# A change to a kernel

A Trainium2 kernel in raw Bass. Each change is traced through the code before it is run; then its result is given, and at the end why.

## The inputs

From the reference program:

~~~python
D_MODEL = 1024
BATCH = 1
SEQ = 512
DEPTH = 1
SB_HEADS = 16
SB_HEAD_DIM = 64
SB_WIDTH = SB_HEADS * SB_HEAD_DIM
RET_HEADS = 4
RET_QK_DIM = 256
RET_V_DIM = 2 * RET_QK_DIM
RET_QK_WIDTH = RET_HEADS * RET_QK_DIM
RET_V_WIDTH = RET_HEADS * RET_V_DIM
N_BRANCH = 2
BLOCK = 128
D_FF = -(-8 * D_MODEL // (3 * 256)) * 256
ROPE_BASE = 10000.0
EPS = 1e-6
N_MOD = 6
IN_SPLITS = (SB_WIDTH, 2 * SB_WIDTH, 3 * SB_WIDTH,
             3 * SB_WIDTH + RET_QK_WIDTH,
             3 * SB_WIDTH + 2 * RET_QK_WIDTH,
             3 * SB_WIDTH + 2 * RET_QK_WIDTH + RET_V_WIDTH,
             3 * SB_WIDTH + 2 * RET_QK_WIDTH + 2 * RET_V_WIDTH)
IN_WIDTH = 3 * SB_WIDTH + 2 * RET_QK_WIDTH + 2 * RET_V_WIDTH + N_BRANCH * D_MODEL
MEM_LEN = 256
MIX_WIDTH = D_MODEL
GDN_HEADS = 4
GDN_HEAD_DIM = 128
GDN_WIDTH = GDN_HEADS * GDN_HEAD_DIM
CFM_WIDTH = MIX_WIDTH - GDN_WIDTH
GDN_SHORT_CONV = 4
CHUNK = 64
CFM_KERNEL = 31
XATTN_HEADS = 4
D_FF_2 = 2816
FFN_CONV = 3
def setup_inputs(seed=0):
    out = dict(first_inputs(seed))
    for name, value in second_inputs(seed + 1).items():
        if name != "x":
            out[name + "_2"] = value
    return out
def setup_inputs(seed=0):
    import zlib
    import numpy as np
    out = dict(_drawn_inputs(seed))
    spreads = {}
    factors = {'g_norm1': 3.233,
     'b_branch': 8.0,
     'g_norm2': 3.221,
     'cfm_ln_b_2': 4.643,
     'ffn_conv_b_2': 3.966,
     'cfm_dw_b_2': 2.728}
    for name, (base, spread) in spreads.items():
        noise = np.random.default_rng([zlib.crc32(name.encode()), seed]).standard_normal(out[name].shape)
        drawn = base * np.exp(spread * noise) if base else spread * noise
        out[name] = jnp.asarray(drawn.astype(out[name].dtype))
    for name, factor in factors.items():
        out[name] = (out[name] * factor).astype(out[name].dtype)
    return out
~~~

## The kernel

This version passes the check below. Parts that the changes do not touch are left out, as marked.

~~~python
from contextlib import ExitStack, contextmanager
import numpy as np
import concourse.bass as bass
from concourse import mybir
F32 = mybir.dt.float32
F32R = mybir.dt.float32r
BF16 = mybir.dt.bfloat16
ALU = mybir.AluOpType
ACT = mybir.ActivationFunctionType
AX = mybir.AxisListType
P = 128
D = 1024
KT = D // P
T = 512
NB = T // P
# ... lines 16 to 23 left out
RET_VT = 4
D_FF = 2816
FT = D_FF // P
# ... lines 27 to 29 left out
GDN_H = 4
CONV_G = 4
CONV_C = 31
CONV_F = 3
# ... lines 34 to 61 left out
    def own(self, ins):
        ins.then_inc(self.sem, 1)
        self.at = self.at + 1
        self.eng.wait_ge(self.sem, self.at.val())
    def next(self, n=1):
        self.at = self.at + n
        self.eng.wait_ge(self.sem, self.at.val())
# ... lines 69 to 86 left out
TILES = [
    ("first", 188), ("gdn_in", 25), ("mix_out", 8), ("kv", 8), ("xq", 8), ("x_val", 8), ("xo", 4),
# ... lines 89 to 108 left out
SMALL = [("ones", P), ("ident", P), ("neg_tri", P), ("keep", P), ("tri", P)]
SM0, N_SMALL = starts(SMALL)
def shape_tables():
# ... lines 112 to 120 left out
    small = np.concatenate([
        np.ones((P, P)), s == t,
# ... lines 123 to 127 left out
    halves = np.concatenate([-1.0 * ((ti % 2 == 1) & (si == ti - 1)) if l == 0 else 1.0 * ((si % 2 == 1) & (ti == si - 1))
                             for l, (si, ti) in enumerate(zip(*b))], axis=1)
    return big, small, halves.astype(mybir.dt.np(BF16))
def build_program(nc, dram):
    ctx = ExitStack()
    with ctx:
# ... lines 134 to 152 left out
        small = fixed("small", (P, N_SMALL))
# ... lines 154 to 157 left out
        eps = fixed("eps", (P, 2))
# ... lines 159 to 166 left out
        rcol = fixed("rcol", (P, 32))
# ... lines 168 to 210 left out
        (qkvf, sgate, cfin, cfy, gb, gbt, egr, kb, kdec, bt, dect, xt3, gcols), _ = overlay(
            over, ("qkvf", (P, 12, T), F32), ("sgate", (P, GDN_H, T), F32), ("cfin", (P, CFM_T, T + CONV_C - 1), F32),
            ("cfy", (P, CFM_T, T), F32), ("gb", (P, T), F32), ("gbt", (P, NB, 36), F32), ("egr", (P, GDN_H, T), F32),
            ("kb", (P, GDN_H * T), F32), ("kdec", (P, GDN_H * T), F32), ("bt", (P, NB, T), F32), ("dect", (P, NB, T), F32),
# ... lines 215 to 242 left out
        aux = ctx.enter_context(nc.psum_tensor("aux", [P, 6 * T], F32))
# ... lines 244 to 252 left out
        S = {n: sem(n) for n in (
# ... lines 254 to 258 left out
            "hs_ready", "hrecip_ready", "tap_ready", "tap_used", "normed", "norm_hi", "x_ready",
# ... lines 260 to 265 left out
            "logits_ready", "scaled", "tap_made", "conv_ready", "kvq_ready", "gsq_ready", "gstat_done", "groot_ready", "k_normed", "q_normed",
            "cfin_ready", "gc_row", "egr_ready", "gc_masked", "dec_ready", "beta_row", "kb_ready",
            "kk_done", "xt_ready", "x_turned", "x_first", "kv_turned", "kv_token", "zz_done", "zs_ready",
            "xz_done", "x_upd", "x_new", "qk_done", "at_ready", "wt_done", "nwt_ready", "vnew_done", "vnew_ready", "o_done",
            "o_ready", "s_done", "s_ready", "qe_ready", "cf_pool", "cf_dve", "cfsum_done", "cfc_ready", "cfsq_ready",
            "cfn_ready", "osq_ready", "ostat_done", "on_ready", "gdn_over",
# ... lines 272 to 279 left out
        def _(sp_):
            def load(u):
# ... lines 282 to 284 left out
                if u.i is None:
                    src = dram["weights"][u.c]
                else:
                    src = dram["weights"][bass.ds(u.val(), 1), :, :].rearrange("a p n -> (a p) n")
                sp_.dma_start(raw[s][:], src).then_inc(raw_loaded[s], 16)
            sp_.dma_start(cols[:], dram["cols"]).then_inc(S["consts_loaded"], 16)
            sp_.dma_start(small[:], dram["small"]).then_inc(S["consts_loaded"], 16)
# ... lines 292 to 300 left out
            def load_units(first, end):
                with sp_.Fori(0, (end - first) // 4) as i:
                    for j in range(4):
                        load(At(first + j, i, 4))
# ... lines 305 to 331 left out
        def _(pool):
# ... lines 333 to 349 left out
            def split_units(first, end):
                with pool.Fori(0, (end - first) // RING) as i:
                    for j in range(RING):
                        split_lo(At(first + j, i, RING))
            split_units(0, U0["gdn_in"])
            def next_phase(first, end):
                for j in range(AHEAD):
                    split_lo(At(first + j))
                add_squares()
                split_lo(At(first + AHEAD))
                split_units(first + RING, end)
# ... lines 361 to 382 left out
            for j in range(AHEAD):
                split_lo(At(U0["kv"] + j))
            for k in range(KT):
                split_lo(At(U0["kv"] + AHEAD + k))
                if k:
                    add_square(k - 1)
            split_lo(At(U0["kv"] + AHEAD + KT))
            add_square(KT - 1)
            split_units(U0["kv"] + AHEAD + KT + 1, U0["up"])
            next_phase(U0["up"], NU)
        @block.scalar
        def _(act):
            step = Count(act, S["act_step"])
            own = {n: Count(act, S[n]) for n in S}
            def f(out, in_, func=ACT.Copy, **kw):
                return nc.scalar.activation(out, in_, func, **kw)
            def split_hi(u):
                if u.i is None and u.c >= NU:
                    return
                s = u.slot(RING)
                act.wait_ge(raw_loaded[s], (u.div(RING).val() + 1) * 16)
                if u.i is not None or u.c >= RING:
                    act.wait_ge(unit_used, (u + (1 - RING)).val())
                f(w_hi[s][:], raw[s][:]).then_inc(hi_ready, 1)
# ... lines 407 to 412 stand in the diff
                    own["norm_hi"].own(f(x_hi[:, k, :], tn[:, k % 2, :], ACT.Identity,
                                         bias=mod[:, shift * KT + k:shift * KT + k + 1]))
            def square_tile(k):
                if k >= 3:
                    own["rsq_used"].next()
                own["rsq_ready"].own(f(tn[:, k % 2, :] if k else sqacc[:], resid[:, k, :], ACT.Square))
            def scaled_tile(k, gain):
                own["res_ready"].next()
                own["norm_hi"].own(f(x_hi[:, k, :], resid[:, k, :], scale=gain[:, k:k + 1]))
                square_tile(k)
                if k == KT - 1:
                    own["rsq_used"].next(2)
            def scaled_hi(gain):
                for k in range(KT):
                    scaled_tile(k, gain)
            def residual_squares():
                for k in range(KT):
                    own["res_ready"].next()
                    square_tile(k)
                own["rsq_used"].next(2)
            def normed_hi():
                for k in range(KT):
                    own["normed"].next()
                    own["norm_hi"].own(f(x_hi[:, k, :], tn[:, k % 2, :]))
# ... lines 437 to 447 left out
            for half in range(2):
# ... lines 449 to 451 left out
                for b in range(NB):
                    bk = (4 * half + b) % 6
                    own["v_ready"].own(f(v_sb[:, b, half * T:(half + 1) * T], aux[:, bk * T:(bk + 1) * T]))
            nc.scalar.preload_act_table_set("natural_log_exp_and_others")
            u, t = At(U0["sb_qk"]), At(0)
            def qk_tile(u, t, dst, scale):
                split_hi(u + AHEAD)
                act.wait_ge(unit_used, (u + 1).val())
                own["qk_hi_ready"].own(f(dst[:], bank(t), scale=scale))
            qk_tile(u, At(0), qt_hi, SC)
            qk_tile(u + 1, At(1), kt_hi, 1.0)
            def pair(p):
                u, t = At(U0["sb_qk"] + 2 + 3 * p), At(2 if p == 0 else 1 + 4 * p)
                def exp(h):
                    own["z_ready"].next()
                    step.own(f(sp[h][:], aux[:, 3 * T * h:3 * T * h + TRI], ACT.Abs))
                    step.own(f(sp[h][:], sp[h][:], ACT.Exp, scale=-1.0))
                def log(h):
                    own["log_ready"].own(f(sp[h][:], sp[h][:], ACT.Ln, bias=1.0))
# ... lines 471 to 473 left out
                def probability(h):
                    own["log_a_ready"].next()
                    own["prob_ready"].own(f(prob[h][:], aux[:, 3 * T * h:3 * T * h + TRI], ACT.Exp))
# ... lines 477 to 495 left out
                step.own(f(gates[:, p, :], bank(t), ACT.Identity, bias=cols[:, C0["b_branch"] + p:C0["b_branch"] + p + 1]))
# ... lines 497 to 538 left out
            with loop(act, 2, [(own["gate_ready"], 4), (own["merged_f"], 4), (own["merged_hi"], 4)]) as i:
                for n in range(4):
# ... lines 541 to 543 left out
                    own["gate_ready"].own(f(gate_t[:, n % 2, :], bank(At(n)), ACT.Sigmoid,
                                            bias=cols[:, bass.ds(i * 4 + (C0["b_branch"] + KT + n), 1)]))
# ... lines 546 to 566 left out
            for j in range(24):
                split_hi(At(U0["ff_out"] + j + AHEAD))
                if j == 8:
                    own["nega_ready"].own(f(nega[0:GDN_H, 0:1], cols[0:GDN_H, C0["a_log"]:C0["a_log"] + 1], ACT.Exp))
                    nc.scalar.preload_act_table_set("sqrt_and_others")
                if j in next_hi:
                    k = next_hi[j]
                    own["res_ready"].next()
                    own["norm_hi"].own(f(x_hi[:, k, :], resid[:, k, :], scale=gain1[:, k:k + 1]))
            f(sqt[:], resid[:, KT - 1, :], ACT.Square).then_inc(S["sq_ready"], 1)
            own["stat_ready"].next()
            step.own(f(rcol[:, 0:NB], rs[:, 1:2 * NB:2], ACT.Sqrt, scale=1.0 / D, bias=eps[:, 1:2]))
            own["root_ready"].own(f(rcol[:, NB:2 * NB], rs[:, 0:2 * NB:2], ACT.Sqrt, scale=1.0 / D, bias=eps[:, 0:1]))
# ... lines 580 to 586 left out
            def cfm_taps(m):
                for _ in range(min(m, len(taps))):
# ... lines 589 to 592 left out
                    if j == 0:
                        own["tap_ready"].own(f(cfy[:, n, :], x, ACT.Identity, scale=w,
                                               bias=cols[:, C0["cfm_b"] + n:C0["cfm_b"] + n + 1]))
# ... lines 596 to 598 left out
                    own["tap_ready"].own(f(product(made[0]), x, scale=w))
# ... lines 600 to 604 left out
            step.own(f(abx[0:GDN_H, :], logits[0:GDN_H, :], ACT.Identity, bias=dt))
            step.own(f(abt[0:GDN_H, :], logits[0:GDN_H, :], ACT.Abs, bias=dt))
            step.own(f(abt[0:GDN_H, :], abt[0:GDN_H, :], ACT.Exp, scale=-1.0))
            own["ab_ready"].own(f(abt[0:GDN_H, :], abt[0:GDN_H, :], ACT.Ln, bias=1.0))
            def cfm_gate(n):
                split_hi(g0 + CFM + 2 * n + AHEAD)
                own["logits_ready"].next()
                own["gate_ready"].own(f(gate_t[:, n % 2, :], gate_t[:, n % 2, :], ACT.Sigmoid))
                split_hi(g0 + CFM + 2 * n + 1 + AHEAD)
                if n >= 2:
                    cfm_taps(2)
            def row_exps(c):
                own["gc_row"].next()
                own["egr_ready"].own(f(egr[:, :, c * P:(c + 1) * P],
                                       aux[:, c * T:(c + 1) * T].rearrange("p (h n) -> p h n", h=GDN_H), ACT.Exp))
            def decays(c):
                own["gc_masked"].next()
                for h in range(GDN_H):
                    ins = f(dect[:, c, h * P:(h + 1) * P], aux[:, c * T + h * P:c * T + (h + 1) * P], ACT.Exp,
                            bias=ngc[:, c * 4 + h:c * 4 + h + 1])
                    (step if h < 3 else own["dec_ready"]).own(ins)
            for n in range(3):
                cfm_gate(n)
            own["gc_done"].next()
            own["egc_ready"].own(f(egc[:], aux[:, 5 * T:5 * T + 16], ACT.Exp))
            for c in range(NB):
                row_exps(c)
            cfm_taps(2)
            own["gc_seen"].next()
            for c in range(NB):
# ... lines 635 to 643 stand in the diff
                own["scaled"].next()
                last = C0["gdn_conv"] + (k + 1) * CONV_G - 1
                own["tap_made"].own(f(y, bank(t), scale=cols[:, last:last + 1]))
                cfm_taps(EARLY_POOL)
                own["conv_ready"].next()
                own["kvq_ready"].own(f(y, y, ACT.Silu))
# ... lines 650 to 663 stand in the diff
                own["x_first"].own(f(xm[:, c, :], aux[:, c * T:(c + 1) * T]))
            assert made[0] <= LATE_TAPS
            for j in range(25, 28):
                split_hi(g0 + j + AHEAD)
                cfm_taps(1)
            for n in range((LEVELS - 1) * NB):
                cfm_taps(1 + n % 2)
                if n < (LEVELS - 2) * NB:
                    own["x_turned"].next()
                    own["x_new"].own(f(xt[n % NB], aux[:, (4 + n % 2) * T:(5 + n % 2) * T]))
            def w_turned(c):
                own["wt_done"].next()
                own["nwt_ready"].own(f(solve[:, c % 2, :], aux[:, 0:T], scale=-1.0))
            for c in range(NB):
                own["vnew_done"].next()
                own["vnew_ready"].own(f(solve[:, 2 + c % 2, :], aux[:, T:2 * T]))
                if c + 1 < NB:
                    w_turned(c + 1)
                cfm_taps(1)
                own["o_done"].next()
                own["o_ready"].own(f(vf[:, :, c * P:(c + 1) * P],
                                     aux[:, 3 * T:4 * T].rearrange("p (h n) -> p h n", h=GDN_H)))
                cfm_taps(2)
            own["osq_ready"].own(f(kdec[:], flat(vf), ACT.Square))
            cfm_taps(len(taps))
            own["ostat_done"].next()
            own["groot_ready"].own(f(rcol[:, 0:16], aux[:, 4 * T:4 * T + 16], ACT.Sqrt, bias=eps[:, 0:1], scale=1.0 / P))
# ... lines 691 to 697 left out
            for k in range(CFM_T):
                own["cfn_ready"].next()
                step.own(f(cfy[:, k, :], cfy[:, k, :], ACT.Silu, bias=cols[:, C0["ln_b"] + k:C0["ln_b"] + k + 1]))
# ... lines 701 to 707 left out
            own["memroot_ready"].own(f(rcol[:, 0:2], aux[:, 4 * T:4 * T + 2], ACT.Sqrt, scale=1.0 / D, bias=eps[:, 0:1]))
# ... lines 709 to 723 left out
            for half in range(2):
# ... lines 725 to 731 left out
                for b in range(2):
                    bk = 2 * half + b
                    own["vm_ready"].own(f(vm[:, b, half * T:(half + 1) * T], aux[:, bk * T:(bk + 1) * T]))
            XSC = (KT // XH * P) ** -0.5
            def exps(h):
                own["xmax_ready"].next()
                for t in range(NB):
                    ins = f(px[:, h % 2, t, :], aux[:, (h % 2) * 2 * T + t * MEM:(h % 2) * 2 * T + (t + 1) * MEM], ACT.Exp,
                            scale=XSC, bias=xcols[:, h % 2, 0, t:t + 1], accum_out=xcols[:, h % 2, 1, t:t + 1])
# ... lines 741 to 774 left out
            with loop(act, FT // 2, [(own["conv0_ready"], 4), (own["conv2_ready"], 4), (own["silu2_ready"], 2),
                                     (own["hidden_f"], 2), (own["hidden_hi"], 2)]) as i:
                def first_tap(n, m):
# ... lines 778 to 782 left out
                    own["conv0_ready"].own(f(tn[:, m, :], bank(t), ACT.Identity, scale=w, bias=b))
# ... lines 784 to 795 left out
        def _(dve):
# ... lines 797 to 808 left out
            def evict(dst, t, end=None):
                (end or step).own(V.tensor_tensor(dst, bank(t), rs_sb, ALU.mult))
                free(t)
            dve.wait_ge(S["consts_loaded"], 48)
            sm = {n: small[:, SM0[n]:SM0[n] + P] for n, _ in SMALL}
            ready = own["consts_ready"]
            step.own(V.memset(eps[:, 0:1], EPS))
            ready.own(V.memset(eps[:, 1:2], EPS * EPS))
            ready.own(V.tensor_copy(negtri_r[:], sm["neg_tri"]))
            ready.own(V.tensor_scalar(negone_r[:], sm["ones"], -1.0, None, ALU.mult))
# ... lines 819 to 821 left out
            def ada(w, dst, k):
                c = c_act[:, k:k + 1]
                if k == 0:
                    return V.tensor_scalar(dst[:], w, c, None, ALU.mult)
                return V.scalar_tensor_tensor(dst[:], w, c, dst[:], ALU.mult, ALU.add)
            def invert():
                own["root_ready"].next()
                own["recip_ready"].own(V.reciprocal(rcol[:, 0:NB], rcol[:, 0:NB]))
# ... lines 830 to 863 left out
            def qk_low(t, hi, lo, scale):
                own["qk_hi_ready"].next()
                own["qk_ready"].own(V.scalar_tensor_tensor(lo[:], bank(t), scale, hi[:].bitcast(F32), ALU.mult, ALU.subtract))
                free(t)
            def pair(p):
# ... lines 869 to 872 left out
                def keep(h):
                    for n, (part, width) in enumerate(((sp[h][:, 0:2 * T], T), (sp[h][:, TRI_AT[3]:TRI], P))):
# ... lines 875 to 912 left out
            def rotate(u, dst):
                a, b = bank(At(0)), bank(At(1))
                dve.wait_ge(unit_used, (u + 1).val())
                step.own(V.tensor_tensor(dst[:, 0, :], a, cos, ALU.mult))
                step.own(V.tensor_tensor(dst[:, 1, :], a, sin, ALU.mult))
# ... lines 918 to 920 left out
                step.own(V.tensor_tensor(dst[:, 0, :], dst[:, 0, :], sqt[:], ALU.subtract))
                step.own(V.tensor_tensor(sqt[:], b, cos, ALU.mult))
                free(At(1))
                own["qk_rot"].own(V.tensor_tensor(dst[:, 1, :], dst[:, 1, :], sqt[:], ALU.add))
            def square(src, first, last):
                end = own["sq_ready"] if last else step
                if first:
                    end.own(V.tensor_tensor(sqacc[:], src, src, ALU.mult))
                else:
                    step.own(V.tensor_tensor(sqt[:], src, src, ALU.mult))
# ... lines 931 to 1043 left out
            own["recip_ready"].own(V.reciprocal(rcol[:, 0:2 * NB], rcol[:, 0:2 * NB]))
# ... lines 1045 to 1117 left out
                evict(gate_t[:, n % 2, :], t, own["logits_ready"])
                for k in range(2 * n, 2 * n + 2):
                    final_norm(k)
                if n == 1:
                    own["gb_turned"].next()
                    own["gbt_ready"].own(V.tensor_copy(
                        gbt[:], aux[:, 5 * T:6 * T].rearrange("p (c n) -> p c n", c=NB)[:, :, 0:36]))
                if n == 0:
                    own["ab_ready"].next()
                    step.own(V.scalar_tensor_tensor(abx[0:GDN_H, :], abx[0:GDN_H, :], 0.0, abt[0:GDN_H, :], ALU.max, ALU.add))
                    own["gb_ready"].own(V.tensor_scalar(gb[0:GDN_H, :], abx[0:GDN_H, :], nega[0:GDN_H, 0:1], None, ALU.mult))
                if n >= 2:
                    cfm_taps(2)
                dve.wait_ge(unit_used, U0["gdn_in"] + CFM + 2 * n + 2)
                step.own(V.tensor_tensor(bank(t + 1), bank(t + 1), rs_sb, ALU.mult))
                own["gate_ready"].next()
                own["cfin_ready"].own(V.tensor_tensor(cfin[:, n, CONV_C - 1:], bank(t + 1), gate_t[:, n % 2, :], ALU.mult))
                free(t + 1)
            cfm_tile(0)
            cfm_tile(1)
            cfm_tile(2)
            own["egc_ready"].next()
            own["gc_seen"].own(V.tensor_scalar(ngc[:], aux[:, 5 * T:5 * T + 16], -1.0, None, ALU.mult))
            step.own(V.tensor_tensor(bg.rearrange("p (c h) -> p c h", c=NB), gbt[:, :, 32:36],
                                     egc.rearrange("p (c h) -> p c h", c=NB), ALU.mult))
# ... lines 1143 to 1151 stand in the diff
                own["kb_ready"].own(V.tensor_tensor(kb[:].rearrange("p (h n) -> p h n", h=GDN_H)[:, :, c * P:(c + 1) * P],
                                                    kf[:, :, c * P:(c + 1) * P], heads(aux[:, b * T:(b + 1) * T]), ALU.mult))
            def lower(c):
                b = 2 + c
                own["kk_done"].next()
                own["dec_ready"].next()
                step.own(V.tensor_tensor(bt[:, c, :], aux[:, b * T:(b + 1) * T], dect[:, c, :], ALU.mult))
                if c == 0:
                    dve.wait_ge(S["tap_used"], TN_TAPS)
                step.own(V.tensor_tensor(heads(xt[c]), heads(bt[:, c, :]), repeat(halves[:, 0, :]), ALU.mult))
                own["xt_ready"].own(V.tensor_tensor(heads(xt[c]), repeat(sm["ident"]), heads(xt[c]), ALU.add))
            def beta_v(c):
                b = 2 + c
                own["kv_turned"].next()
                own["kv_token"].own(V.tensor_tensor(vf[:, :, c * P:(c + 1) * P], heads(aux[:, b * T:(b + 1) * T]),
                                                    spread(gbt[:, c, 32:36]), ALU.mult))
            def token_k(c):
                b, cc = 2 + c % 2, slice(c * T, (c + 1) * T)
                own["kv_turned"].next()
                k = heads(aux[:, b * T:(b + 1) * T])
                step.own(V.tensor_tensor(heads(kb[:, cc]), k, spread(bg[:, c * 4:c * 4 + 4]), ALU.mult))
                own["kv_token"].own(V.tensor_tensor(heads(kdec[:, cc]), k,
                                                    heads(dect[:, c, :])[:, :, P - 1:P].broadcast_to([P, GDN_H, P]),
                                                    ALU.mult))
            def conv_tile(k):
                t, y = t0 + KVQ + k, qkvf[:, k, :]
                dve.wait_ge(unit_used, U0["gdn_in"] + KVQ + k + 1)
                own["scaled"].own(V.tensor_tensor(bank(t), bank(t), rs_sb, ALU.mult))
                cfm_taps(1)
                own["tap_made"].next()
                for d in range(1, CONV_G):
                    w = param("gdn_conv", k * CONV_G + CONV_G - 1 - d)
                    ins = V.scalar_tensor_tensor(y[:, d:], bank(t)[:, 0:T - d], w, y[:, d:], ALU.mult, ALU.add)
                    (step if d < CONV_G - 1 else own["conv_ready"]).own(ins)
                free(t)
            for k in range(GDN_H):
# ... lines 1188 to 1196 stand in the diff
            beta_k(1)
            conv_tile(7)
            beta_k(2)
            beta_k(3)
            lower(0)
            conv_tile(8)
            lower(1)
            cfm_taps(1)
            conv_tile(9)
            lower(2)
            beta_v(0)
            beta_v(1)
            conv_tile(10)
            lower(3)
            cfm_taps(1)
            conv_tile(11)
            beta_v(2)
            beta_v(3)
            def gate_tile(n):
# ... lines 1216 to 1229 stand in the diff
            norm_q(0)
            token_k(2)
            token_k(3)
            gate_tile(2)
            norm_q(1)
            step.own(V.tensor_copy(egl.rearrange("p (c h) -> p h c", c=NB), egr[:, :, P - 1:T:P]))
            gate_tile(3)
            def keep_halves(n):
                own["zz_done"].next()
                own["zs_ready"].own(V.tensor_tensor(heads(solve[:, n % 2, :]), heads(aux[:, (n % 2) * T:(n % 2 + 1) * T]),
                                                    repeat(halves[:, 1 + n // NB, :]), ALU.mult))
            n_solve = (LEVELS - 1) * NB
            keep_halves(0)
            for n in range(n_solve):
                if n + 1 < n_solve:
                    keep_halves(n + 1)
                if n in (3, 7, 11, 15):
                    query_decay(n // 4)
                elif n % 2 == 0:
                    cfm_taps(1)
                own["xz_done"].next()
                c, b = n % NB, n % 2
                if n < n_solve - NB:
                    own["x_upd"].own(V.tensor_tensor(xm[:, c, :], xm[:, c, :], aux[:, (2 + b) * T:(3 + b) * T], ALU.subtract))
# ... lines 1254 to 1275 left out
            own["groot_ready"].next()
            own["hrecip_ready"].own(V.reciprocal(rcol[:, 0:16], rcol[:, 0:16]))
# ... lines 1278 to 1282 left out
            def low(k, src):
                own["norm_hi"].next()
                own["x_ready"].own(V.tensor_tensor(x_lo[:, k, :], src, x_hi[:, k, :].bitcast(F32), ALU.subtract))
            own["hs_ready"].next()
# ... lines 1287 to 1303 left out
            def sublayer_tile(t, dst):
                step.own(V.tensor_copy(dst, bank(t)))
                free(t)
                sublayer_sums(dst)
            def sublayer_sums(dst):
                step.own(V.tensor_tensor(sqt[:], dst, dst, ALU.mult))
# ... lines 1310 to 1314 left out
            for n in range(KT):
                dve.wait_ge(unit_used, U0["mix_out"] + n + 1)
                sublayer_tile(At(T0["mix_out"] + n), yv[:, n, :])
                if n == 3:
                    own["memroot_ready"].next()
                    own["hrecip_ready"].own(V.reciprocal(rcol[:, 0:2], rcol[:, 0:2]))
                elif n == 4:
                    own["hs_ready"].next()
# ... lines 1323 to 1342 left out
            def normalize(h):
                own["px_ready"].next()
                step.own(V.reciprocal(xcols[:, h % 2, 1, :], xcols[:, h % 2, 1, :]))
# ... lines 1346 to 1385 left out
            with loop(dve, FT // 2, [(step, 4), (own["conv0_ready"], 4), (own["conv2_ready"], 4),
                                     (own["silu2_ready"], 2), (own["hidden_f"], 2), (own["hidden_hi"], 2),
                                     (own["hidden"], 2)]) as i:
                for n in range(2):
                    for m in range(2):
                        t = At(T0["up"] + 2 * n + m, i, 4)
                        own["conv0_ready"].next()
                        for d in range(1, CONV_F):
                            at_ = i * (4 * CONV_F) + (C0["ff_conv"] + (2 * n + m) * CONV_F + CONV_F - 1 - d)
                            w, y = cols[:, bass.ds(at_, 1)], tn[:, m, d:]
# ... lines 1396 to 1418 left out
        def _(pe):
            own = {n: Count(pe, S[n]) for n in S}
            M = nc.tensor.matmul
            ones = small[:, SM0["ones"]:SM0["ones"] + P]
            ident = small[:, SM0["ident"]:SM0["ident"] + P]
# ... lines 1424 to 1429 left out
            def three(out, a_hi, a_lo, b_hi, b_lo, first, last):
                M(out, a_hi, b_hi, start=first, stop=False)
                M(out, a_hi, b_lo, start=False, stop=False)
                return M(out, a_lo, b_hi, start=False, stop=last)
            def wt(w, k):
                return w[:, k * P:(k + 1) * P]
            def pair_tiles(u, t, hi, lo, ready):
# ... lines 1437 to 1439 left out
                for k in range(KT):
                    ready.next()
                    for j, (wh, wl) in enumerate(w):
# ... lines 1443 to 1460 left out
            def token_tiles(u, banks, hi=x_hi, lo=x_lo, ready=None):
                for j in range(4):
                    wh, wl = weights(u + j)
                    for kk in range(2):
# ... lines 1465 to 1467 left out
                        for b, bk in enumerate(banks):
                            m = three(aux[:, bk * T:(bk + 1) * T],
# ... lines 1470 to 1472 left out
            def column_sums(at_, sources, blocks=NB):
                for k, src in enumerate(sources):
                    for b in range(blocks):
                        m = M(aux[:, at_ + b:at_ + b + 1], src[:, b * P:(b + 1) * P], ones[:, 0:1],
                              start=k == 0 and b == 0, stop=k == len(sources) - 1, skip_group_check=True)
                return m
            def spread(at_, col, blocks=NB):
                for b in range(blocks):
                    m = M(aux[:, at_ + b * P:at_ + (b + 1) * P], rcol[:, col + b:col + b + 1].broadcast_to([P, P]), ident,
# ... lines 1482 to 1493 left out
            def modulation(src, m=0):
                for n in range(KT):
                    at_ = 4 * T + m * KT + n
                    ins = M(aux[:, at_:at_ + 1], src[:, n * P:(n + 1) * P], ones[:, 0:1], start=True, stop=True)
# ... lines 1498 to 1513 left out
            def values(t):
                wait_bank(t)
                own["vp_ready"].next()
                for j in range(NB):
                    a, w = TRI_AT[j], TRI_W[j]
                    for h in range(2):
                        r = slice(h * SB_DIM, (h + 1) * SB_DIM)
                        m = M(bank(t)[r, j * P:T], vp[:, j, r], prob[h][:, a:a + w], start=j == 0, stop=j == NB - 1)
                m.then_inc(S["tile_done"], 1)
            def log_a(h):
                own["sp_split"].next()
                for j in TRI_ORDER:
                    a, w = TRI_AT[j], TRI_W[j]
                    for part in (sp_hi[h], sp_lo[h]):
                        M(zp[h][:, a:a + w], negtri_r[:], part[:, a:a + w], start=False, stop=False, skip_group_check=True)
                        for l in range(j + 1, NB):
                            b, v = TRI_AT[l], TRI_W[l]
                            M(zp[h][:, a + w - v:a + w], negone_r[:], part[:, b:b + v],
                              start=False, stop=False, skip_group_check=True)
                    m = M(zp[h][:, a:a + P], ident_b[:], mask_b[:], start=False, stop=True, skip_group_check=True)
                m.then_inc(S["log_a_ready"], 1)
            def scores():
                for j in TRI_ORDER:
                    a, w = TRI_AT[j], TRI_W[j]
                    for n, (k, q) in enumerate(((kt_hi, qt_hi), (kt_hi, qt_lo), (kt_lo, qt_hi))):
                        for h in range(2):
                            r = slice(h * SB_DIM, (h + 1) * SB_DIM)
                            m = M(zp[h][:, a:a + w], k[r, j * P:(j + 1) * P], q[r, j * P:T], start=n == 0 and j != 3,
                                  stop=n == 2, skip_group_check=True)
                m.then_inc(S["z_ready"], 2)
            def gate_half(u, t, first):
                if first:
                    wait_bank(t)
                wh, wl = weights(u)
                for k in range(0, KT // 2) if first else range(KT // 2, KT):
                    m = three(bank(t), wt(wh, k), wt(wl, k), x_hi[:, k, :], x_lo[:, k, :], k == 0, k == KT - 1)
                if not first:
# ... lines 1551 to 1581 left out
            with loop(pe, RET_H, [(own["qk_rot"], 2), (own["rv_ready"], 4), (own["rsc_ready"], 1), (own["sq_ready"], 1), (own["recip_ready"], 1),
# ... lines 1583 to 1590 left out
                for j in TRI_ORDER:
                    a, w = TRI_AT[j], TRI_W[j]
                    for k in range(RET_QT):
                        m = M(aux[:, a:a + w], rk[:, k, j * P:(j + 1) * P], rq[:, k, j * P:T],
# ... lines 1595 to 1598 left out
                for e in range(RET_VT):
                    t = t0 + 6 + e
                    wait_bank(t)
                    for j in range(NB):
                        a, w = TRI_AT[j], TRI_W[j]
                        m = M(bank(t)[:, j * P:T], rv[:, j, e * P:(e + 1) * P], rsc[:, a:a + w],
# ... lines 1605 to 1612 left out
                def project(n, e):
                    wh, wl = weights(u0 + 12 + n // 2)
                    at_, t = (n % 2) * RET_VT + e, t0 + 12 + n
                    m = three(bank(t), wt(wh, at_), wt(wl, at_), orh[:, e, :], orl[:, e, :], e == 0, e == RET_VT - 1)
# ... lines 1617 to 1628 left out
            def tiles(phase, n, t0, hi, lo, first=0):
                with pe.Fori(0, (n - first) // 4) as i:
                    for k in range(4):
                        tile(At(U0[phase] + first + k, i, 4), At(t0 + first + k, i, 4), hi, lo)
            tiles("merge", KT, t_ret + 80, x_hi, x_lo)
            lead("out", t_ret + 88, m_hi, m_lo, own["merged"])
            tiles("out", KT, t_ret + 88, m_hi, m_lo, first=4)
            stat_spread()
            lead("ff_in", t_ret + 96, x_hi, x_lo, own["x_ready"])
            tiles("ff_in", 2 * FT, t_ret + 96, x_hi, x_lo, first=4)
            def down(phase, t0, hi, lo):
                own["hidden"].next(FT - 2)
                done = own["hidden"].at
                own["hidden"].skip(2)
                with pe.Fori(0, 2) as i:
                    for n in range(4):
                        t = At(t0 + n, i, 4)
                        wait_bank(t)
                        for k in range(FT):
                            if n == 0 and k >= FT - 2:
                                pe.wait_ge(S["hidden"], (done + (k + 3 - FT)).val())
                            at_ = n * FT + k
                            u = At(U0[phase] + at_ // KT, i, 12)
                            if at_ % KT == 0 or k == 0:
                                wh, wl = weights(u)
                            m = three(bank(t), wt(wh, at_ % KT), wt(wl, at_ % KT), hi[:, k, :], lo[:, k, :],
                                      k == 0, k == FT - 1)
                            if at_ == 4 * FT - 1:
                                weights(u + 1)
                                m.then_inc(unit_used, 2)
                            elif at_ % KT == KT - 1:
# ... lines 1660 to 1664 left out
            tri = small[:, SM0["tri"]:SM0["tri"] + P]
            def two_stats():
                own["sq_ready"].next(2)
                for k, (src, w, n) in enumerate(((sqacc, two_sums[:, KT:KT + 1], 0), (spare, two_sums[:, KT:KT + 1], 1),
                                                 (sqt, two_sums[:, KT:KT + 1], 0), (sqt, two_sums[:, KT - 1:KT], 1))):
                    for b in range(NB):
                        at_ = 5 * T + 2 * b + n
                        m = M(aux[:, at_:at_ + 1], src[:, b * P:(b + 1) * P], w, start=k == 0 and b == 0,
# ... lines 1673 to 1691 left out
            for c in range(NB):
                m = nc.tensor.transpose(aux[:, 5 * T + c * P:5 * T + (c + 1) * P], gb[:, c * P:(c + 1) * P], ident)
            m.then_inc(S["gb_turned"], 1)
            gdn_tile(4)
            def gc_rows(c):
                for h in range(GDN_H):
                    m = M(aux[:, c * T + h * P:c * T + (h + 1) * P], gbt[:, c, h:h + 1].broadcast_to([P, P]), tri,
                          start=h == 0, stop=True, skip_group_check=True)
                m.then_inc(S["gc_row"], 1)
            def mask_row(c):
                own["egr_ready"].next()
                for h in range(GDN_H):
                    m = M(aux[:, c * T + h * P:c * T + (h + 1) * P], ident_b[:], causal_b[:], start=False, stop=True,
                          skip_group_check=True)
                m.then_inc(S["gc_masked"], 1)
            own["gbt_ready"].next()
            M(aux[:, 5 * T:5 * T + 16], tri, gbt[:, :, 0:GDN_H], start=True, stop=True).then_inc(S["gc_done"], 1)
            gc_rows(0)
            gc_rows(1)
            gdn_tile(5)
            gc_rows(2)
            gc_rows(3)
            gdn_tile(6)
            for c in range(NB):
# ... lines 1716 to 1722 stand in the diff
            def head_spread(heads, first):
# ... lines 1724 to 1729 stand in the diff
                    m = M(aux[:, at_:at_ + P], gbt[:, c, 32 + h:33 + h].broadcast_to([P, P]), ident, start=True, stop=True)
                m.then_inc(S["beta_row"], 1)
            def products(c):
                own["kb_ready"].next()
                for h in range(GDN_H):
                    at_ = slice(h * T + c * P, h * T + (c + 1) * P)
                    m = M(aux[:, (2 + c) * T + h * P:(2 + c) * T + (h + 1) * P], kf[:, h, c * P:(c + 1) * P], kb[:, at_],
                          start=True, stop=True)
                m.then_inc(S["kk_done"], 1)
            def to_tokens(src, c, bk):
                for h in range(GDN_H):
                    m = nc.tensor.transpose(aux[:, bk * T + h * P:bk * T + (h + 1) * P], src[:, h, c * P:(c + 1) * P], ident)
                m.then_inc(S["kv_turned"], 1)
            def turn(c):
# ... lines 1744 to 1755 stand in the diff
            beta_row(1)
            gdn_tile(16)
            products(0)
            products(1)
            beta_row(2)
            beta_row(3)
            gdn_tile(17)
            products(2)
            products(3)
            gdn_tile(18)
            own["xt_ready"].next(2)
            pe.wait_ge(S["kvq_ready"], 2 * GDN_H)
            to_tokens(vf, 0, 2)
            to_tokens(vf, 1, 3)
            gdn_tile(19)
            gdn_tile(20)
# ... lines 1772 to 1795 stand in the diff
            own["q_normed"].next()
            def each(bk, lhs, rhs):
                for h in range(GDN_H):
                    hh = slice(h * P, (h + 1) * P)
                    m = M(aux[:, bk * T + h * P:bk * T + (h + 1) * P], lhs[:, hh], rhs[:, hh], start=True, stop=True)
                return m
            n_solve = (LEVELS - 1) * NB
            early = n_solve - NB
            def update(n):
                c, b = n % NB, n % 2
                own["zs_ready"].next()
                if n < early:
                    each(2 + b, xt[c], solve[:, b, :]).then_inc(S["xz_done"], 1)
                else:
                    each(4 + b, solve[:, b, :], xt[c]).then_inc(S["xz_done"], 1)
            def turn_back(n):
                c, b = n % NB, 4 + n % 2
                pe.wait_ge(S["x_upd"], n + 1)
                if n >= 2:
                    own["x_new"].next()
                for h in range(GDN_H):
                    m = nc.tensor.transpose(aux[:, b * T + h * P:b * T + (h + 1) * P], xm[:, c, h * P:(h + 1) * P], ident)
                m.then_inc(S["x_turned"], 1)
            for n in range(n_solve):
                if n < 2:
# ... lines 1821 to 1836 left out
            def within(c):
                if c:
                    own["at_ready"].next()
                for h in range(GDN_H):
                    m = M(aux[:, 2 * T + h * P:2 * T + (h + 1) * P], kf[:, h, c * P:(c + 1) * P],
# ... lines 1842 to 1846 left out
            for c in range(NB):
                vn, before = solve[:, 2 + c % 2, :], state[(c + 1) % 2]
                for h in range(GDN_H):
                    hh = slice(h * P, (h + 1) * P)
                    m = M(aux[:, T + h * P:T + (h + 1) * P], xt[c][:, hh], vf[:, h, c * P:(c + 1) * P],
                          start=h == 0, stop=c == 0, skip_group_check=True)
                if c:
                    own["nwt_ready"].next()
                    own["s_ready"].next()
                    for h in range(GDN_H):
                        hh = slice(h * P, (h + 1) * P)
                        m = M(aux[:, T + h * P:T + (h + 1) * P], solve[:, c % 2, hh], before[:, hh], start=False, stop=True,
                              skip_group_check=True)
                m.then_inc(S["vnew_done"], 1)
                if c + 1 < NB:
                    w_turned(c + 1)
                own["vnew_ready"].next()
                if c + 1 < NB:
                    each(4, kdec[:, c * T:(c + 1) * T], vn).then_inc(S["s_done"], 1)
                pe.wait_ge(S["at_ready"], c + 1)
                if c:
                    pe.wait_ge(S["o_ready"], c)
                for h in range(GDN_H):
                    hh, out = slice(h * P, (h + 1) * P), aux[:, 3 * T + h * P:3 * T + (h + 1) * P]
                    m = M(out, vn[:, hh], att[c % 2][:, hh], start=True, stop=c == 0)
                    if c:
                        m = M(out, before[:, hh], egr[:, h, c * P:(c + 1) * P], start=False, stop=True)
                m.then_inc(S["o_done"], 1)
# ... lines 1875 to 1881 stand in the diff
                m = M(rs, ones, cfy[:, k, :], start=k == 0, stop=k == CFM_T - 1)
            m.then_inc(S["cfsum_done"], 1)
            own["hrecip_ready"].next()
            head_spread(range(GDN_H), 0)
            own["cfsq_ready"].next()
            stat([kb[:, k * T:(k + 1) * T] for k in range(CFM_T)])
            spread_rs()
            u, t = At(U0["mix_out"]), At(T0["mix_out"])
            pair_tiles(u, t, x_hi, x_lo, own["x_ready"])
            tile(u + 2, t + 2, x_hi, x_lo)
            own["memsq_ready"].next()
            column_sums(4 * T, [msq[:, k * MEM:(k + 1) * MEM] for k in range(KT)], 2).then_inc(S["memstat_done"], 1)
            tile(u + 3, t + 3, x_hi, x_lo)
            own["hrecip_ready"].next()
            spread(4 * T, 0, 2).then_inc(S["hs_ready"], 1)
            for n in range(4, 8):
                tile(u + n, t + n, x_hi, x_lo)
            stat()
            own["mem_ready"].next()
            for n in range(KT):
                tile(At(U0["kv"] + n), At(T0["kv"] + n), mem_hi, mem_lo, width=MEM)
                if n == 0:
                    spread_rs()
            token_tiles(At(U0["kv"] + 8), (0, 1), mem_hi, mem_lo)
            stat()
# ... lines 1907 to 1911 left out
            def scores(h):
# ... lines 1913 to 1916 left out
                for t in range(NB):
                    for k in range(2):
                        m = M(aux[:, b + t * MEM:b + (t + 1) * MEM], qx[:, 2 * h + k, t * P:(t + 1) * P],
# ... lines 1920 to 1930 left out
            def value(h):
                own["pxt_ready"].next()
                for d in range(2):
                    t, k = At(T0["xq"] + V_AT[2 * h + d]), 2 * h + d
                    wait_bank(t)
                    for mt_ in range(2):
                        m = M(bank(t), vm[:, mt_, k * P:(k + 1) * P], pxt[:, h % 2, mt_ * T:(mt_ + 1) * T],
                              start=mt_ == 0, stop=mt_ == 1)
                    m.then_inc(S["tile_done"], 1)
            def project(n, first, end):
                wh, wl = weights(At(U0["xo"] + n))
                for k in range(first, end):
# ... lines 1943 to 1985 left out
            tiles("up", 2 * FT, T0["up"], x_hi, x_lo, first=4)
# ... lines 1987 to 2066 left out
def laid_out(i):
# ... lines 2068 to 2070 left out
    tables, small, halves = shape_tables()
    ada = i["w_ada"][0].reshape(KT, P, N_MOD, D).transpose(2, 0, 1, 3).reshape(-1, P, UNIT)
    x = i["x"][0].T.reshape(KT, P, T).transpose(1, 0, 2)
    arrays = {
        "weights": np.concatenate([stream[n] for n, _ in PHASES]), "ada": ada,
        "cols": np.concatenate([params[n] for n, _ in COLS], 1), "small": small, "tables": tables, "x": x,
# ... lines 2077 to 2079 left out
def kernel(**inputs):
# ... lines 2081 to 2084 left out
    dram = {n: nc.dram_tensor(f"in_{n}", a.shape, mybir.dt.from_np(a.dtype), kind="ExternalInput").ap()
            for n, a in arrays.items()}
    dram["out"] = nc.dram_tensor("out", (P, KT, T), F32, kind="ExternalOutput").ap()
# ... lines 2088 to 2091 left out
~~~

## The check

Each version is built for the chip and then run in the instruction-level simulator with its race detector on. The run must end, and the outputs must be finite and agree with the reference within bounds. A version can fail by a data race, a semaphore race, a deadlock, NaN or inf, wrong values, a read of memory that it has not written, or a refusal by the build. The simulator fills memory that was never written with NaN and refuses most reads of bytes that still belong to an earlier tile. The race detector takes semaphore waits and drains, with what follows from them, as order. Queue order serves between TensorE's matmuls and transposes, except in the row-tile case below; on another engine it does not order a compute instruction's write after an earlier compute instruction's read, whatever the distance. It also counts as data races, when nothing orders them, two engines on one PSUM bank and 32-partition quadrant, reads included; two matmuls from different row tiles of one tiling mode into one bank and quadrant; and two Pool instructions in which different Q7 cores both read or both write the same 16 partitions, the cores being counted from each operand's start partition. A wait on an engine's compute instruction covers its earlier compute instructions. Most reads of SBUF or PSUM bytes last written under another tensor's name are refused, padding included.

## Change 1, to the kernel above

~~~diff
--- before.py
+++ after.py
@@ -407,6 +407,9 @@
             def root(scale):
                 own["stat_ready"].next()
                 own["root_ready"].own(f(rcol[:, 0:NB], rs[:, 0:NB], ACT.Sqrt, scale=scale, bias=eps[:, 0:1]))
+            def roots(sums, scale, dst, done, small=0):
+                step.own(f(sums, sums, ACT.Ln, scale=scale, bias=eps[:, small:small + 1]))
+                done.own(f(dst, sums, ACT.Exp, scale=-0.5))
             def norm_hi(shift):
                 for k in range(KT):
                     own["normed"].next()
@@ -635,9 +638,11 @@
                 decays(c)
             cfm_gate(3)
             cfm_taps(2)
-            def roots_of_heads():
-                own["gstat_done"].next()
-                own["groot_ready"].own(f(rcol[:, 0:16], aux[:, 5 * T:5 * T + 16], ACT.Sqrt, bias=eps[:, 0:1]))
+            def roots_of_heads(first, n):
+                own["gstat_done"].next(n)
+                sums = aux[:, first * T:(first + n) * T]
+                nc.scalar.preload_act_table_set("natural_log_exp_and_others")
+                roots(sums, 1.0, sums, own["groot_ready"])
             for k in range(3 * GDN_H):
                 u, t, y = g0 + KVQ + k, t0 + KVQ + k, qkvf[:, k, :]
                 split_hi(u + AHEAD)
@@ -650,14 +655,15 @@
                 if k // GDN_H != 1:
                     own["gsq_ready"].own(f(kdec[:, (k % GDN_H) * T:(k % GDN_H + 1) * T], y, ACT.Square))
                 if k == GDN_H:
-                    roots_of_heads()
+                    roots_of_heads(0, GDN_H)
             for n in range(GDN_H):
                 split_hi(g0 + GATE + n + AHEAD)
                 own["logits_ready"].next()
                 step.own(f(sgate[:, n, :], sgate[:, n, :], ACT.Silu))
                 cfm_taps(EARLY_POOL)
                 if n == 0:
-                    roots_of_heads()
+                    roots_of_heads(0, 2)
+                    roots_of_heads(4, 2)
             for c in range(NB):
                 own["x_turned"].next()
                 act.wait_ge(unit_used, U0["gdn_in"] + 28)
@@ -1143,9 +1149,6 @@
             cfm_taps(1)
             cfm_tile(3)
             cfm_taps(2)
-            def inverse_of_roots():
-                own["groot_ready"].next()
-                own["hrecip_ready"].own(V.reciprocal(rcol[:, 0:16], rcol[:, 0:16]))
             def beta_k(c):
                 b = c % 2
                 own["beta_row"].next()
@@ -1188,9 +1191,8 @@
                 conv_tile(k)
                 cfm_taps(1)
             conv_tile(4)
-            inverse_of_roots()
             conv_tile(5)
-            own["hs_ready"].next()
+            own["groot_ready"].next()
             own["k_normed"].own(V.tensor_tensor(flat(kf), flat(kf), aux[:, 0:4 * T], ALU.mult))
             conv_tile(6)
             beta_k(0)
@@ -1216,14 +1218,13 @@
                 dve.wait_ge(unit_used, U0["gdn_in"] + GATE + n + 1 if n < GDN_H - 1 else U0["gdn_in"] + 28)
                 evict(sgate[:, n, :], t0 + GATE + n, own["logits_ready"])
             def norm_q(n):
-                own["hs_ready"].next()
+                own["groot_ready"].next()
                 q = flat(qf[:, 2 * n:2 * n + 2, :])
-                own["q_normed"].own(V.scalar_tensor_tensor(q, q, P ** -0.5, aux[:, 4 * T:6 * T], ALU.mult, ALU.mult))
+                own["q_normed"].own(V.scalar_tensor_tensor(q, q, P ** -0.5, aux[:, 4 * n * T:(4 * n + 2) * T], ALU.mult, ALU.mult))
             def query_decay(h):
                 (step if h < GDN_H - 1 else own["qe_ready"]).own(V.tensor_tensor(egr[:, h, :], egr[:, h, :], qf[:, h, :],
                                                                                 ALU.mult))
             gate_tile(0)
-            inverse_of_roots()
             token_k(0)
             token_k(1)
             gate_tile(1)
@@ -1716,7 +1717,7 @@
                 mask_row(c)
             for n in range(7, 14):
                 gdn_tile(n)
-            def head_sums(at_, src):
+            def column_head_sums(at_, src):
                 for h in range(GDN_H):
                     m = column_sums(at_ + h * NB, [src[:, h * T:(h + 1) * T]])
                 return m
@@ -1724,6 +1725,10 @@
                 for n, h in enumerate(heads):
                     m = spread((first + n) * T, h * NB)
                 m.then_inc(S["hs_ready"], 1)
+            def head_sums(h, bk):
+                own["gsq_ready"].next()
+                M(aux[:, bk * T:(bk + 1) * T], ones, kdec[:, h * T:(h + 1) * T], start=True, stop=True
+                  ).then_inc(S["gstat_done"], 1)
             def beta_row(c):
                 for h in range(GDN_H):
                     at_ = (c % 2) * T + h * P
@@ -1744,12 +1749,10 @@
                 for h in range(GDN_H):
                     m = nc.tensor.transpose(aux[:, c * T + h * P:c * T + (h + 1) * P], xt[c][:, h * P:(h + 1) * P], ident)
                 m.then_inc(S["x_turned"], 1)
-            own["gsq_ready"].next(GDN_H)
-            head_sums(5 * T, kdec).then_inc(S["gstat_done"], 1)
+            pe.wait_ge(S["dec_ready"], NB)
+            for h in range(GDN_H):
+                head_sums(h, h)
             gdn_tile(14)
-            own["hrecip_ready"].next()
-            pe.wait_ge(S["dec_ready"], NB)
-            head_spread(range(4), 0)
             gdn_tile(15)
             own["k_normed"].next()
             beta_row(0)
@@ -1772,24 +1775,21 @@
             own["xt_ready"].next(2)
             to_tokens(vf, 2, 4)
             to_tokens(vf, 3, 5)
-            turn(0)
-            turn(1)
             gdn_tile(21)
             own["kv_token"].next(4)
-            own["gsq_ready"].next(GDN_H)
-            head_sums(5 * T, kdec).then_inc(S["gstat_done"], 1)
+            for h, bk in enumerate((0, 1, 4, 5)):
+                head_sums(h, bk)
             to_tokens(kf, 0, 2)
             to_tokens(kf, 1, 3)
             gdn_tile(22)
-            own["hrecip_ready"].next()
-            head_spread((0, 1), 4)
             own["kv_token"].next(2)
             to_tokens(kf, 2, 2)
             to_tokens(kf, 3, 3)
             gdn_tile(23)
+            own["kv_token"].next(2)
             own["q_normed"].next()
-            head_spread((2, 3), 4)
-            own["kv_token"].next(2)
+            turn(0)
+            turn(1)
             turn(2)
             turn(3)
             gdn_tile(24, extra=3)
@@ -1875,7 +1875,7 @@
                 if c + 1 < NB:
                     within(c + 1)
             own["osq_ready"].next()
-            head_sums(4 * T, kdec).then_inc(S["ostat_done"], 1)
+            column_head_sums(4 * T, kdec).then_inc(S["ostat_done"], 1)
             own["cf_dve"].next(2)
             own["cf_pool"].next()
             for k in range(CFM_T):
~~~

### Trace

1. The diff, hunk by hunk.
- ACT gains `roots(sums, scale, dst, done, small)`: Ln in place, then Exp with scale -0.5.
- ACT `roots_of_heads(first, n)` takes `gstat_done` by n, works on aux banks first..first+n-1, and signals `groot_ready`.
- Calls: (0, 4) at k=4; (0, 2) and (4, 2) at gate 0.
- DVE loses `inverse_of_roots` (`hrecip_ready`, rcol). K normalisation waits for `groot_ready`.
- DVE `norm_q(n)` waits for `groot_ready` and reads banks 0-1 or 4-5.
- PE: the old column form is renamed `column_head_sums`. The new `head_sums(h, bk)` does one ones-matmul from kdec into bank bk.
- PE K phase: the `dec_ready` wait moves ahead of four sums in banks 0..3; the spread goes.
- PE Q phase: sums go to banks 0,1,4,5. `turn(0)` and `turn(1)` move to after tile 23, and the spreads go.
- PE output phase: it calls the renamed function.

2. ACT arithmetic. The old chain was Sqrt(sum + eps), reciprocal, broadcast. The new one is Ln(1.0·sum + `eps[:, 0:1]`), then Exp(-0.5·value), which is (sum+eps)^-0.5. The sum is non-negative and EPS keeps the Ln argument positive. `step.own(f(sums, sums, ACT.Ln...` increments and waits before Exp reads the same bytes, so same-engine read-after-write is ordered. PSUM is readable and writable by ScalarE in fp32, as the Trainium skill's PSUM page says. A four-bank operand is 2048 fp32, inside the listed PSUM free size. `eps` is written by DVE near the start of its stream, and ACT has long since passed waits on later DVE work. Exp's error of order 1e-5 relative touches only a norm scale. Closed.

3. The matmul. `M(aux[:, bk*T:(bk+1)*T], ones, kdec[:, h*T:(h+1)*T], start=True, stop=True)` has a [128,128] stationary, a [128,512] moving operand and one full bank out. All fp32. Out[m,n] is the sum over p of kdec[p,n], equal on every partition m. The old spread gave the same per-token value on every partition. Banks later reused by `beta_row` or transposes get `start=True` or a transpose, so no stale has_written state matters.

4. Semaphore counts.
- `gsq_ready`: ACT signals at k=0..3 and k=8..11, 8 in all. PE takes 4 then 4, one per head.
- `gstat_done`: PE signals 4 then 4. ACT waits to 4, then 6, then 8.
- `groot_ready`: ACT signals 1 (K), 2 and 3 (Q), then 4 at the output root. DVE takes 1 after `conv_tile(5)`, 2 and 3 in `norm_q`, and 4 before the printed `hrecip_ready` reciprocal.
- `hrecip_ready`: two DVE signals and two PE waits are gone. The output pair and the memory pair remain matched.
- `hs_ready`: one K and two Q signals are gone with three DVE waits. The output `head_spread` still matches its DVE `next`.
All balance.

5. K phase banks. Who last touched banks 0..3 before `head_sums(h, h)`? `decays(c)` on ACT read them, after the mask rows. `pe.wait_ge(S["dec_ready"], NB)` now stands before the first sum, so it covers the overwrite. ACT waits for `gstat_done` 4 before its four-bank Ln, so it does not meet head 3's matmul. PE meanwhile runs tiles 14 and 15 through `bank(t)`, outside the six aux banks. DVE reads 0:4T only after `groot_ready` 1, and `beta_row(0)` waits for `own["k_normed"].next()`. No bank is shared at one time.

6. K phase liveness. PE needs squares 0..3, which ACT issues before k=4. They need conv tiles 0..3, i.e. tiles 9..12, all issued in `range(7, 14)`. ACT at k=4 needs tile 13, also issued, and then only PE's sums. DVE's `conv_tile(5)` needs tile 14, which follows the sums, and ACT's k=5 tap, which follows the roots. PE's `k_normed` wait stands after tile 15, whose bank is freed by `conv_tile(4)`. No cycle.

7. kdec reuse. At k=8 ACT overwrites kdec's first quarter; it had already waited for `gstat_done` 4, so the K reads are done. In the Q phase DVE's `token_k(0)` overwrites kdec with decayed keys. The old barrier `inverse_of_roots` before it is gone. Can the write reach kdec before PE reads the squares? `token_k(0)` waits for `kv_turned` 5, signalled by `to_tokens(kf, 0, 2)`, which stands on PE after all four `head_sums`. MATMULs complete in program order, and a wait on an engine's compute instruction covers its earlier compute instructions. The write of ACT's squares is covered too, since PE waited for `gsq_ready`. Closed by the PE order, not by the removed wait.

8. Q phase banks before the sums. Banks 0 and 1 were last filled by `beta_row(2)` and `beta_row(3)` and read by `beta_k`; `products(2)` and `products(3)` waited for `kb_ready` up to 4. The moved `turn(0)`, `turn(1)` no longer stand there. Banks 4 and 5 hold `to_tokens(vf, 2, 4)` and `(vf, 3, 5)`, read by `beta_v(2)` and `beta_v(3)`; `own["kv_token"].next(4)` precedes the sums. ACT's later access inherits that order through `gstat_done`.

9. Q phase reads. Heads 0,1,2,3 map to banks 0,1,4,5. `roots_of_heads(0, 2)` waits for 6 and edits banks 0-1; `(4, 2)` waits for 8 and edits 4-5. `norm_q(0)` reads 0:2T with q heads 0-1, and `norm_q(1)` reads 4T:6T with heads 2-3. While ACT edits 4-5, DVE reads 0-1, 2-3 or the tile banks, and PE writes 0-3 and the tile banks. Each DVE instruction has one PSUM tensor input.

10. The moved turns. `turn(0)` and `turn(1)` overwrite banks 0-1, which `norm_q(0)` reads. Immediately before stands `own["q_normed"].next()`, value 1, i.e. `norm_q(0)` done. `turn(2)` and `turn(3)` use banks 2-3, last read by `token_k(2)` and `token_k(3)`; `own["kv_token"].next(2)` reaches 8 before them. Their source xt was waited for twice by `xt_ready.next(2)`. Banks 4-5 are next used in the solve, after the second `q_normed.next()` that follows tile 24.

11. Q phase liveness. DVE goes gate 0, token 0, token 1, gate 1, norm 0, token 2, token 3, gate 2, norm 1, gate 3.
- Gate 0 needs tile 21, ahead of the sums. Sums need squares up to k=11 and `beta_v(3)`, both before gate 0 on their engines.
- Tile 22 needs `conv_tile(11)`'s free. Tile 23 needs gate 0's free and `kv_token` 6 from token 0/1.
- Norm 0 needs ACT at gate 0, which needs the logits of gate 0 and the sums.
- PE's wait for `q_normed` 1 and `kv_token` 8 stands after tile 23, whereas DVE reaches both before gate 2.
- ACT's `x_turned` waits stand after gate 3, whose tile 24 follows all four turns, so the delayed turns block nobody.
No cycle.

12. Remaining users. rcol is now not written between DVE's reciprocal of `rcol[:, 0:2 * NB]` and the output root; `column_head_sums(4 * T, kdec)` keeps the old column layout for that root, and its `[:, 0:16]` is filled by four heads of four blocks. The preload of `natural_log_exp_and_others` names a set already used for Ln and Exp. The Silu that follows needs another set; the skill's ScalarE page says a back-end pass puts a load before each activation that needs one. The left-out start of the solve loop (1821 to 1836) is not touched by the diff.

13. Weighing. No fault was met. The riskiest new accesses are DVE's write of kdec in `token_k(0)` without the old root barrier, closed by `kv_turned` behind the sums in PE order, and `turn(0)` over bank 0, closed by `own["q_normed"].next()`. The forecast is that the version passes; the residue is in lines left out and in the numeric bound.

Verdict before the run: it passes the check (chance of passing: 90 in 100).

### Result

The version passed the check.

## Why change 1 passed

A near version failed with a data race:

~~~text
RaceCondition: Single-core race (core 0)
WRITE(kdec_129) without proper synchronization with prior op READ(kdec_129) which is PE instruction #6012, but this WRITE is only synchronized with PE instructions through #5983.
Prior Instruction I-10070 :  PE Matmult wait:S[gsq_ready]>=7 out=[dt.float32@aux_set+2048:[[3072, 128], [1, 512]]] in=[dt.float32@kdec_129_set+1024:[[2048, 128], [1, 512]], dt.float32@small_65_set:[[640, 128], [1, 128]]] start_tensor_calc=True stop_tensor_calc=True tile_size=(128, 128) tile_position=(0, 0)  update:S[gstat_done]++1
[cut]
~~~

From that version to this one:

~~~diff
--- before.py
+++ after.py
@@ -662,5 +662,6 @@
                 step.own(f(sgate[:, n, :], sgate[:, n, :], ACT.Silu))
                 cfm_taps(EARLY_POOL)
-                if n in (0, 2):
+                if n == 0:
+                    roots_of_heads(0, 2)
                     roots_of_heads(4, 2)
             for c in range(NB):
@@ -1220,5 +1221,5 @@
                 own["groot_ready"].next()
                 q = flat(qf[:, 2 * n:2 * n + 2, :])
-                own["q_normed"].own(V.scalar_tensor_tensor(q, q, P ** -0.5, aux[:, 4 * T:6 * T], ALU.mult, ALU.mult))
+                own["q_normed"].own(V.scalar_tensor_tensor(q, q, P ** -0.5, aux[:, 4 * n * T:(4 * n + 2) * T], ALU.mult, ALU.mult))
             def query_decay(h):
                 (step if h < GDN_H - 1 else own["qe_ready"]).own(V.tensor_tensor(egr[:, h, :], egr[:, h, :], qf[:, h, :],
@@ -1775,10 +1776,8 @@
             to_tokens(vf, 2, 4)
             to_tokens(vf, 3, 5)
-            turn(0)
-            turn(1)
             gdn_tile(21)
             own["kv_token"].next(4)
-            head_sums(0, 4)
-            head_sums(1, 5)
+            for h, bk in enumerate((0, 1, 4, 5)):
+                head_sums(h, bk)
             to_tokens(kf, 0, 2)
             to_tokens(kf, 1, 3)
@@ -1788,8 +1787,8 @@
             to_tokens(kf, 3, 3)
             gdn_tile(23)
+            own["kv_token"].next(2)
             own["q_normed"].next()
-            head_sums(2, 4)
-            head_sums(3, 5)
-            own["kv_token"].next(2)
+            turn(0)
+            turn(1)
             turn(2)
             turn(3)
~~~

The riskiest point is `kdec`. ACT stores the q squares there, PE reads them in `head_sums`, then DVE overwrites each quarter in `token_k`. DVE waits only for `kv_turned`, and the old root barrier before `token_k(0)` is gone. What keeps it right is `for h, bk in enumerate((0, 1, 4, 5)):` standing before `to_tokens(kf, 0, 2)`. All four reads precede every `kv_turned` increment that releases a `token_k`, and the check states that a wait on an engine's compute instruction covers its earlier compute instructions.

The near version ran `head_sums(2, 4)` and `head_sums(3, 5)` after `gdn_tile(23)`, behind `to_tokens(kf, 3, 3)`. The message's read fits `head_sums(2, 4)`: `aux` offset 2048 is bank 4, `kdec` offset 1024 is head 2, and `gsq_ready` is at 7. The write is likely `token_k(2)`, which fills that quarter and is ordered only through #5983, likely the last transpose of `to_tokens(kf, 2, 2)`. Read #6012 comes later, so nothing holds the write back. The rule comes from the check and is confirmed by the message.

Banks 0 and 1 became available for the early sums because `turn(0)` and `turn(1)` moved behind `own["q_normed"].next()`.

The trace in hindsight. The forecast was right. Step 7 decided it: `kv_turned` 5 stands behind all four sums, and that is the order the near version lacked. Step 10 closes the related overwrite of banks 0 and 1. The semaphore totals recount: `gstat_done` 4, 6, 8, `groot_ready` 1 to 4, `kv_token` 4, 6, 8. Steps 5, 6 and 11 rest partly on left-out definitions of `bank`, `gdn_tile` and the tile offsets; step 12 assumes that Silu needs another table set and that no left-out line writes `rcol` in that stretch. The pass settles, for the simulator, step 13's doubts about left-out lines and the numeric bound. Behaviour on a chip was not run.

To carry over. When a change removes a barrier and a scratch buffer is then reused by another engine, find the semaphore that releases each overwrite and check that every read of that slice is a compute instruction issued before the increment it waits for, and that this increment is on a compute instruction of the reading engine, or comes behind a wait or an explicit drain that covers those reads.
